# A change to a kernel

A Trainium2 kernel in raw Bass. Each change is traced through the code before it is run; then its result is given, and at the end why.

## The inputs

From the reference program:

~~~python
D_MODEL = 1024
BATCH = 1
SEQ = 512
DEPTH = 2
GRID_W = 64
CTX_LEN = 256
CONV_DIM = 512
CONV_K = 31
ML_HEADS = 4
ML_HEAD_DIM = 128
ML_DIM = ML_HEADS * ML_HEAD_DIM
ML_CHUNK = 128
MLA_HEADS = 8
QK_NOPE = 64
QK_ROPE = 32
V_HEAD = 64
Q_LORA = 768
KV_LORA = 256
ROPE_THETA = 10000.0
ROPE_FREQ = QK_ROPE // 4
MLA_SCALE = (QK_NOPE + QK_ROPE) ** -0.5
Q_BLOCK = 128
D_FF = 4 * D_MODEL
N_BRANCH = 3
LN_EPS = 1e-5
COLS = (2 * CONV_DIM, 3 * ML_DIM, ML_DIM, 4 * ML_HEADS, Q_LORA, KV_LORA, QK_ROPE, N_BRANCH * D_MODEL)
IN_SPLITS = tuple(int(s) for s in np.cumsum(COLS)[:-1])
N_IN = int(sum(COLS))
OFF_GIF = COLS[0] + COLS[1] + COLS[2]
DEPTH_2 = 1
PLE_DIM = 256
D_MIX = D_MODEL
W_GRP = D_MIX // 4
N_HEADS_GRP = 4
HEAD_DIM = W_GRP // N_HEADS_GRP
GMLP_CHUNK = 128
RGLRU_CONV = 4
RGLRU_C = 8.0
HGRN_CHUNK = 64
POOL_WINDOWS = (2, 4, 8, 16)
D_FF_2 = 2816
FFN_CONV = 3
EPS = 1e-6
COLS_A = 2 * W_GRP
COLS_B = 2 * W_GRP
COLS_C = 4 * W_GRP
COLS_D = W_GRP
OFF_B = COLS_A
def setup_inputs(seed=0):
    out = dict(first_inputs(seed))
    for name, value in second_inputs(seed + 1).items():
        if name != "x":
            out[name + "_2"] = value
    return out
def setup_inputs(seed=0):
    import zlib
    import numpy as np
    out = dict(_drawn_inputs(seed))
    spreads = {}
    factors = {'ctx': 6.951,
     'c_ctx': 6.052,
     'b_mod': 5.621,
     'b_dw': 8.0,
     'conv_norm_g': 8.0,
     'conv_norm_b': 8.0,
     'mlstm_norm_g': 8.0,
     'q_norm_g': 8.0,
     'w_uq': 8.0,
     'kv_norm_g': 8.0,
     'w_ukv': 3.712,
     'w_mla_out': 3.668,
     'b_out': 8.0,
     'b1': 8.0,
     'b2': 8.0,
     'norm1_g_2': 3.866,
     'a_ln_g_2': 128.163,
     'a_ln_b_2': 125.559,
     'b_ba_2': 154.335,
     'b_bx_2': 58.915,
     'c_norm_g_2': 86.627,
     'norm2_g_2': 13.272,
     'ffn_conv_b_2': 13.236,
     'norm3_g_2': 200.0,
     'final_g_2': 24.188,
     'a_bs_2': 17.13,
     'b_conv_b_2': 20.849,
     'd_scale_2': 13.355,
     'p_2': 8.0,
     'w_pe_2': 8.0,
     'w_pg_2': 8.0}
    for name, (base, spread) in spreads.items():
        noise = np.random.default_rng([zlib.crc32(name.encode()), seed]).standard_normal(out[name].shape)
        drawn = base * np.exp(spread * noise) if base else spread * noise
        out[name] = jnp.asarray(drawn.astype(out[name].dtype))
    for name, factor in factors.items():
        out[name] = (out[name] * factor).astype(out[name].dtype)
    return out
~~~

## The kernel

This version passes the check below. Parts that the changes do not touch are left out, as marked.

~~~python
from contextlib import ExitStack
import numpy as np
import concourse.bass as bass
from concourse import mybir
F32 = mybir.dt.float32
F32R = mybir.dt.float32r
I32 = mybir.dt.int32
ALU = mybir.AluOpType
ACT = mybir.ActivationFunctionType
AX = mybir.AxisListType
P = 128
D = 1024
# ... lines 13 to 15 left out
NTX, NT = TX // P, T // P
# ... lines 17 to 27 left out
CHUNK_ORDER = [[4, 5, 0, 1, 2, 3], [5, 4, 3, 2, 1, 0]]
# ... lines 29 to 39 left out
BRANCHES = [("mla", 2, "w_mla_out"), ("conv", 0, "w_conv_out"), ("mlstm", 1, "w_mlstm_out")]
# ... lines 41 to 43 left out
        self.sem, self.before = sem, 0
    def at(self, k):
        return self.before + k
# ... lines 47 to 61 left out
def constants():
    ident = np.eye(P, dtype=np.float32)
# ... lines 64 to 140 left out
    runs, core.runs = [], {}
    def add(name, groups, loads, body=4, split=True, looped=True, kts=None):
        before = runs[-1] if runs else None
# ... lines 144 to 148 left out
        core.runs[name] = run
# ... lines 150 to 188 left out
        for branch, b, w in BRANCHES:
# ... lines 190 to 208 left out
    core.run_list = runs
    core.n_groups = runs[-1].first + runs[-1].groups
# ... lines 211 to 239 left out
    core.loaded = max(core.loaded, min(upto, core.n_groups))
# ... lines 241 to 251 left out
def high_part(core, act, run, i, q):
    slot = landed(core, act, run, i, q)
    order = [x for x in range(run.body) if run.split[x]]
    at = order.index(q) - LEAD
    if isinstance(i, int) and i == 0 and at < 0:
        split = [r.first + g for r in core.run_list for g in range(r.groups) if r.split[g % r.body]]
        at = split.index(run.first + q) - LEAD
        if at >= 0:
            act.wait_ge(core.weights_used.sem, split[at] + 1)
    else:
        act.wait_ge(core.weights_used.sem, group_done(core, run, i - (at < 0), order[at]))
    n = run.kts[q] * P
    act.activation(core.ring_high[:, split_slot(run, q), 0:n], core.ring[:, slot, 0:n], ACT.Copy).then_inc(core.high_ready.sem, 1)
def low_part(core, pool, run, i, q):
    n = run.kts[q] * P
    high = core.ring_high[:, split_slot(run, q), 0:n]
    pool.wait_ge(core.high_ready.sem, split_count(run, i, q))
    core.nc.gpsimd.tensor_tensor(core.ring_low[:, split_slot(run, q), 0:n], core.ring[:, (run.first + q) % SLOTS, 0:n],
                                 high.bitcast(F32), ALU.subtract).then_inc(core.split_ready.sem, 1)
# ... lines 271 to 287 left out
def first_low_parts(core, pool, run):
    order = [x for x in range(run.body) if run.split[x]]
    for q in order[:LEAD]:
        low_part(core, pool, run, 0, q)
def bodies(eng, n, before=0):
# ... lines 293 to 300 left out
    at = order.index(q) + LEAD
# ... lines 302 to 305 left out
def first_high_parts(core, act, run):
    order = [x for x in range(run.body) if run.split[x]]
    for q in order[:LEAD]:
        high_part(core, act, run, 0, q)
# ... lines 310 to 313 left out
def gemm(core, f, width=T):
    return bank(core, 2 * f, width)
def product(core, pe, run, i, q, use, f, high, low, kts=KT, width=T, first=True, last=True, m=P, ready=None, cuts=None, between=None, late=0, ks=None, done=True):
# ... lines 317 to 328 left out
        for a, b, at in cuts:
# ... lines 330 to 333 left out
        for a, b, at in cuts:
# ... lines 335 to 343 left out
        mm = with_low(k)
    for k in later:
        with_high(k)
        mm = with_low(k)
    if done:
        mm.then_inc((core.weights_used if done is True else done).sem, 1)
def paired_products(core, pe, run, q, use, f, high, low, ready, width=T, cuts=None, between=None):
    n = [split_count(run, 0, q + g) for g in range(2)]
    outs = [bank(core, 2 * (f + g), 1024) for g in range(2)]
# ... lines 353 to 356 left out
        for a, b, at in cuts:
# ... lines 358 to 361 left out
        for a, b, at in cuts:
# ... lines 363 to 372 left out
        mm = with_low(0, k)
# ... lines 374 to 379 left out
        if between is not None and k in between:
# ... lines 381 to 383 left out
        mm = with_low(1, k)
# ... lines 385 to 394 left out
def view(core, at, n, width=T):
    return core.arena[:, at:at + n * width].rearrange("p (f t) -> p f t", t=width)
A_QT, A_KT, A_VA, A_SIGO = 0, 3072, 6144, 9240
# ... lines 398 to 406 left out
F_KTOK, F_MLA = 6144, 9216
# ... lines 408 to 415 left out
def col(core, name, k=0, n=1):
    return core.vec[:, core.cols[name] + k:core.cols[name] + k + n]
SHARE = 3
def setup_stage(core, a):
# ... lines 420 to 427 left out
    cleared, turned, turn_free = core.flag("rows_cleared"), core.flag("turned"), core.flag("turn_free")
# ... lines 429 to 437 left out
    def load_vectors(eng, lo, hi, loaded):
        eng.wait_ge(cleared.sem, 5)
# ... lines 440 to 454 left out
    def _(pool):
        nc.gpsimd.memset(rows, 0.0).then_inc(cleared.sem, 1)
        nc.gpsimd.memset(core.cond, 0.0).then_inc(cleared.sem, 1)
        nc.gpsimd.memset(core.ones, 1.0).then_inc(cleared.sem, 1)
        nc.gpsimd.memset(core.eps[:, 0:1], LN_EPS).then_inc(cleared.sem, 1)
        nc.gpsimd.memset(core.eps[:, 1:2], RMS_EPS).then_inc(cleared.sem, 1)
# ... lines 461 to 470 left out
    def _(act):
# ... lines 472 to 474 left out
        act.wait_ge(cleared.sem, 2)
# ... lines 476 to 481 left out
    def _(pe):
        pe.wait_ge(base_in.sem, 16)
        pe.wait_ge(cond_in.sem, 32)
        pe.transpose(cond_turn, cond_rows, core.ident[0:2 * KT, 0:2 * KT]).then_inc(cond_turned.sem, 1)
# ... lines 486 to 498 left out
        pe.wait_ge(cleared.sem, 5)
        for n in range(len(tiles)):
            pe.wait_ge(turn_free.sem, KT + n + 1)
            pe.transpose(psum(n)[:, 0:P], rows[:, n, :], core.ident).then_inc(turned.sem, 1)
# ... lines 503 to 534 left out
        mm = pe.matmul(sums[:, 4 * pair:4 * pair + 4], rows(pair), core.cond_pick, start=True, stop=True)
# ... lines 536 to 542 left out
    for at in (8, 32):
# ... lines 544 to 548 left out
class Features:
    def __init__(self, core, high, low):
        self.core, self.high, self.low = core, high, low
# ... lines 552 to 571 left out
    def wait_shared(self, eng, k):
        if k in POOL_TILES:
            eng.wait_ge(self.pool_ready.sem, self.pool_ready.at(POOL_TILES.index(k) + 1))
# ... lines 575 to 584 left out
class Modulated(Features):
# ... lines 586 to 618 left out
    def low_part(self, dve, k):
        by_act = sum(x < k for x in ACT_TILES)
        if k in ACT_TILES:
            dve.wait_ge(self.made_by_act.sem, self.made_by_act.at(by_act + 1))
        else:
            dve.wait_ge(self.made.sem, self.made.at(k + 1 - by_act))
        dve.wait_ge(self.high_made.sem, self.high_made.at(k + 1))
        dve.tensor_tensor(self.low[:, k, 0:self.w], self.tmp[:, k % 2, 0:self.w], self.high[:, k, 0:self.w].bitcast(F32),
                          ALU.subtract).then_inc(self.ready.sem, 1)
# ... lines 628 to 641 left out
        mm = pe.matmul(out[:, a:b], core.ones[rows, :], partial[rows, a:b], start=True, stop=True)
# ... lines 643 to 648 left out
        self.decay = base[:, T + 224:T + 272].rearrange("p (d h c) -> p d h c", d=2, h=4)
        self.rd, self.both = [slice(0, 4), slice(32, 36)], slice(0, 36)
GATES = T + 272
def project_stage(core, l, seam=None):
    nc, both = core.nc, l == 0
    wx = T if both else TX
    runs = {n: core.runs[f"{n}{l}"] for n in ("conv", "cq", "ckv", "small", "o", "qkv")}
# ... lines 656 to 661 left out
    cleared, gate_step, log_ready, rows_turned, row_step, args_ready, row_exp, cols_turned = (core.flag("gates_" + n) for n in (
# ... lines 663 to 666 left out
    chunks = lambda c: slice(c * P, (c + 1) * P)
# ... lines 668 to 670 left out
    qt, kt, sigo = view(core, A_QT, 4), view(core, A_KT, 4), view(core, A_SIGO, 4)
# ... lines 672 to 696 left out
    def _(pool):
# ... lines 698 to 704 left out
        nc.gpsimd.memset(rows[gates.both], 0.0).then_inc(cleared.sem, 1)
        nc.gpsimd.memset(core.gates[gates.both, 0:T + 32], 0.0).then_inc(cleared.sem, 1)
# ... lines 707 to 769 left out
    def _(act):
# ... lines 771 to 783 left out
        for n, (name, g) in enumerate(order):
# ... lines 785 to 805 left out
            elif name == "qkv" and g < 4:
                act.activation(qt[:, g, 0:w], src, ACT.Identity, bias=col(core, f"b_qkv{l}", g)).then_inc(free[f].sem, 1)
            elif name == "qkv" and g < 8:
# ... lines 809 to 811 left out
                act.activation(kt[:, g - 4, 0:w], src, ACT.Identity, bias=kb[:, g - 4:g - 3], scale=ks).then_inc(free[f].sem, 1)
# ... lines 813 to 834 left out
            elif (name, g) == ("o", 3):
# ... lines 836 to 842 left out
                act.wait_ge(cleared.sem, cleared.at(2))
# ... lines 844 to 854 left out
            elif (name, g) == ("qkv", 8):
                act.wait_ge(cols_turned.sem, cols_turned.at(1))
                for d in range(2):
                    for half in range(2):
                        act.activation(gates.colv[:, d, 2 * half:2 * half + 2], turned[half][:, :, :, gates.rd[d]], ACT.Copy)
                    act.activation(gates.decay[:, d].rearrange("p h c -> p (h c)"), fades[d], ACT.Copy)\
                        .then_inc(core.flag("gates_cols_copied").sem, 1)
    @block.vector
    def _(dve):
# ... lines 864 to 897 left out
        def gate_rows():
# ... lines 899 to 915 left out
            for d in range(2):
                for c in range(NT):
                    row(nc.vector.tensor_tensor_scan(back(rows[rd[d], B_, chunks(c)], d), rows[rd[d], W_, 0:P],
                                                     back(rows[rd[d], F_, chunks(c)], d), 0.0, ALU.mult, ALU.add))
# ... lines 920 to 922 left out
            for j in range(NT):
                for d in range(2):
                    c = CHUNK_ORDER[d][j]
# ... lines 926 to 928 left out
                    k = row(nc.vector.tensor_tensor_scan(back(maximum[rd[d], chunks(c)].bitcast(F32R), d), back(rows[rd[d], G, chunks(c)], d),
                                                         back(rows[rd[d], G, chunks(c)], d), mrow[rd[d], 12:13], ALU.max, ALU.max))
# ... lines 931 to 987 left out
    for flag, k in ((squared, 8), (half_summed, 1), (spread_summed, 1), (spread_copied, 2), (totals_ready, 1), (logged, 2), (rstd_step, 10),
                    (scaled, 8), (cleared, 2), (gate_step, 4), (log_ready, 1), (rows_turned, 1), (row_step, core.gate_rows),
# ... lines 990 to 997 left out
    def add(self, x, n, before=0):
# ... lines 999 to 1003 left out
    def __init__(self, core, rstd, half, squares, count=D, name="token"):
        self.core, self.rstd, self.half, self.squares, self.count = core, rstd, half, squares, count
# ... lines 1006 to 1009 left out
        pe.matmul(self.squares, self.core.ones, self.core.square_sum, start=True, stop=True).then_inc(self.summed.sem, 1)
# ... lines 1011 to 1029 left out
def attention_stage(core, l):
# ... lines 1031 to 1040 left out
    at = NT * MLA_HEADS * VH
# ... lines 1042 to 1049 left out
    s = {n: core.flag("at_" + n) for n in (
        "projected", "kr_step", "kr_rotated", "kr_copied", "raw_copied", "rope_step", "q_rotated", "even_copied", "odd_copied",
        "v_copied", "v_copied_by_act", "scored", "max_ready", "exp_ready", "recip_ready", "turned", "copied", "copied_by_act",
# ... lines 1053 to 1063 left out
    steps = ["kr", "perm0", "perm1", "k0", "k1", "k2", "k3"] + [f"v{t}" for t in range(NT - 1)]
# ... lines 1065 to 1069 left out
    def at_group(kind, n):
        g = HEAD_GROUPS[l].index((kind, n))
        return g // 4, g % 4
    def projected(eng, name):
        if name in last_use:
            eng.wait_ge(core.weights_used.sem, group_done(core, run, *at_group(*last_use[name])))
        else:
            eng.wait_ge(s["projected"].sem, s["projected"].at(steps.index(name) + 1))
# ... lines 1078 to 1085 left out
    mod_steps = list(range(0, tiles, 2))
# ... lines 1087 to 1092 left out
    def _(pe):
# ... lines 1094 to 1112 left out
        def conv_sums(tiles):
            spread_sums(core, pe, lambda g: gemm(core, 3), list(enumerate(tiles)), lambda g: True, lambda g: True)\
# ... lines 1115 to 1150 left out
        def score(n):
# ... lines 1152 to 1164 left out
            mm.then_inc(s["scored"].sem, 1)
# ... lines 1166 to 1183 left out
        for n in range(tiles):
# ... lines 1185 to 1193 left out
            for i, k in enumerate(key_tiles(n)):
                mm = pe.transpose(turn[:, k * P:(k + 1) * P], probs[j][:, i * P:(i + 1) * P], core.ident)
            mm.then_inc(s["turned"].sem, 1)
            if j:
# ... lines 1198 to 1200 left out
                for e in range(2):
                    x = 2 * (m % 2) + e
                    mm = pe.matmul(turn[e * VH:(e + 1) * VH, NT * P:(NT + 1) * P], small_recip[:, x:x + 1].to_broadcast([P, VH]),
                                   core.ident, start=True, stop=True)
# ... lines 1205 to 1207 left out
            if n in mod_steps:
                b = mod_steps.index(n)
# ... lines 1210 to 1291 left out
    def _(dve):
# ... lines 1293 to 1309 left out
        def maximum(n):
            dve.wait_ge(s["scored"].sem, s["scored"].at(n + 1))
# ... lines 1312 to 1352 left out
        for n in range(tiles):
# ... lines 1354 to 1365 left out
            if n in mod_steps:
                b = mod_steps.index(n)
# ... lines 1368 to 1385 left out
    for name, k in (("projected", len(steps)), ("kr_step", 2), ("kr_rotated", 1), ("kr_copied", MLA_HEADS), ("raw_copied", 2),
                    ("rope_step", 4), ("q_rotated", 2), ("even_copied", 8), ("odd_copied", 8), ("v_copied", 3), ("v_copied_by_act", 3),
                    ("scored", tiles), ("max_ready", tiles), ("exp_ready", tiles), ("recip_ready", tiles // 2), ("turned", tiles),
# ... lines 1389 to 1391 left out
def mlstm_stage(core, l):
    nc, both = core.nc, l == 0
    qt, kt, sigo = view(core, A_QT, 4), view(core, A_KT, 4), view(core, A_SIGO, 4)
    va = va_view(core)
    mla, mla_out = core.free[:, F_MLA:F_MLA + 4 * T].rearrange("p (f t) -> p f t", t=T), view(core, A_MLA, 4)
    ktok = core.free[:, F_KTOK:F_KTOK + NT * 512].rearrange("p (n h e) -> p n h e", h=4, e=P)
    maxima, ones = core.maxima.rearrange("p (h t) -> p h t", t=T), core.round_ones
    pr = [core.free[:, 3072 + 512 * i:3584 + 512 * i].rearrange("p (h t) -> p h t", t=P) for i in range(2)]
    kw = [core.free[:, 4096 + 512 * i:4608 + 512 * i].rearrange("p (h e) -> p h e", e=P) for i in range(2)]
    inter = core.free[:, 5120:5636].rearrange("p (g e) -> p g e", e=258)
    at = R_CQ
# ... lines 1403 to 1407 left out
    colv, decay, rd = gates.colv, gates.decay, gates.rd
# ... lines 1409 to 1411 left out
    state = [take(516).rearrange("p (h e) -> p h e", e=129) for _ in range(2)]
# ... lines 1413 to 1418 left out
    ident, late = core.picks[:, 0, :], core.picks[:, 1, :]
    corner = [(ident, late), (late, ident)]
    steps = [(d, CHUNK_ORDER[d][j], both or CHUNK_ORDER[d][j] < NTX) for j in range(NT) for d in range(2)]
    n_steps = len(steps)
    outs = [n for n, (d, c, out) in enumerate(steps) if out]
    out_no = {n: k for k, n in enumerate(outs)}
    last_out = {steps[n][1]: n for n in outs}
    fresh = {n: n != last_out[steps[n][1]] for n in outs}
    ntk = NT if both else NTX
    complete = sorted(last_out, key=lambda c: last_out[c])
# ... lines 1429 to 1438 stand in the diff
    pair_of = lambda b: core.ps[:, b * 512:(b + 2) * 512].rearrange("p (g e) -> p g e", e=512)[:, :, 0:258]
    chunks = lambda c: slice(c * P, (c + 1) * P)
    heads_of_act = (1, 2)
    counted, averaged = [0], [0]
    def moments(dve, chunks_done):
        for c in chunks_done:
            dve.wait_ge(s["out_added"].sem, s["out_added"].at(pool_steps[last_out[c]]))
            for h in range(4):
                counted[0] += 1
                nc.vector.bn_stats(six[:, c, h, :], hs[:, c, h, :]).then_inc(s["counted"].sem, 1)
        for c in chunks_done:
            for h in range(4):
                averaged[0] += 1
                dve.wait_ge(s["counted"].sem, s["counted"].at(averaged[0]))
# ... lines 1453 to 1455 left out
    def _(pe):
        def turn_keys(n):
# ... lines 1458 to 1464 stand in the diff
                pe.wait_ge(s["v_copied"].sem, s["v_copied"].at(h - 1))
            for n in range(NT):
                mm = pe.transpose(v_tiles[h % 2][:, chunks(n)], vt_view(core, h)[:, chunks(n)], core.ident)
            mm.then_inc(s["v_turned"].sem, 1)
        for n in range(NT):
# ... lines 1470 to 1481 stand in the diff
                pe.matmul(bank(core, 0, 512)[:, h * P:(h + 1) * P], kt[:, h, chunks(c)], qt[:, h, chunks(c)],
                          start=True, stop=True)
# ... lines 1484 to 1486 left out
            if k == 0:
                pe.wait_ge(s["maxima_ready"].sem, s["maxima_ready"].at(4))
            pe.matmul(above, ones[rd[d], :], maxima[rd[d], :, chunks(c)], start=False, stop=True, skip_group_check=True)\
                .then_inc(s["scored"].sem, 1)
        pe.wait_ge(s["cleared"].sem, s["cleared"].at(3))
# ... lines 1492 to 1506 stand in the diff
            if out:
                k = out_no[n]
                pe.wait_ge(s["p_ready"].sem, s["p_ready"].at(k + 1))
                if k:
                    pe.wait_ge(s["num_ready"].sem, s["num_ready"].at(k))
                for h in range(4):
                    mm = pe.matmul(head_of(4, h), pr[k % 2][:, h, :], va[:, c, h, :], start=True, stop=True)
# ... lines 1514 to 1524 stand in the diff
            d, c, _ = steps[n]
            k = out_no[n]
            act.wait_ge(s["scored"].sem, s["scored"].at(k + 1))
            if k >= 2:
                act.wait_ge(s["attended"].sem, s["attended"].at(k - 1))
            for h in range(4):
                act.activation(pr[k % 2][:, h, :], bank(core, 1, 512)[:, h * P:(h + 1) * P], ACT.Exp, scale=-1.0,
                               bias=colv[:, d, 0, c, h:h + 1]).then_inc(s["decay_ready"].sem, 1)
        if 0 in out_no:
            decays(0)
        for n, (d, c, out) in enumerate(steps):
            if out:
                act.wait_ge(s["products"].sem, s["products"].at(n + 1))
                if out_no[n]:
                    act.wait_ge(s["num_ready"].sem, s["num_ready"].at(out_no[n]))
                for h in range(4):
                    act.activation(inter[:, h // 2, h % 2 * 129:h % 2 * 129 + 129], head_of(2, h), ACT.Copy,
# ... lines 1542 to 1560 stand in the diff
            pool.wait_ge(s["den_step"].sem, s["den_step"].at(3 * (k + 1)))
            values, recip = num[k % 2][:, :, 0:P], den[k % 2][:, 8:12].unsqueeze(2).to_broadcast([P, 4, P])
            if fresh[n]:
                nc.gpsimd.tensor_tensor(hs[:, c], values, recip, ALU.mult).then_inc(added.sem, 1)
            else:
# ... lines 1566 to 1579 stand in the diff
            nc.vector.tensor_copy(core.picks[:, i, :], source).then_inc(s["picks_ready"].sem, 1)
# ... lines 1581 to 1587 stand in the diff
            nc.vector.tensor_tensor(pr[k % 2], bank(core, 0, 512).rearrange("p (h t) -> p h t", t=P), pr[k % 2],
                                    ALU.mult).then_inc(s["p_ready"].sem, 1)
        def advance(n):
# ... lines 1591 to 1597 stand in the diff
            dve.wait_ge(s["attended"].sem, s["attended"].at(k + 1))
            dve.wait_ge(s["inter_scaled"].sem, s["inter_scaled"].at(4 * k + 4))
            if k >= 2:
                dve.wait_ge(s["out_added"].sem, s["out_added"].at(pool_steps[outs[k - 2]]))
            nc.vector.tensor_tensor(num[k % 2].rearrange("p h e -> p (h e)").rearrange("p (g e) -> p g e", e=258), inter,
                                    pair_of(4), ALU.add).then_inc(s["num_ready"].sem, 1)
        def denominator(n):
            d, c, _ = steps[n]
            k, step = out_no[n], s["den_step"]
# ... lines 1607 to 1610 left out
            nc.vector.tensor_tensor(r[:, 4:8], r[:, 0:4], colv[:, d, 3, c, :], ALU.max).then_inc(step.sem, 1)
            dve.wait_ge(step.sem, step.at(3 * k + 2))
            nc.vector.reciprocal(r[:, 8:12], r[:, 4:8]).then_inc(step.sem, 1)
# ... lines 1614 to 1620 stand in the diff
                probs(n + 1)
            if out:
                denominator(n)
            moments(dve, stat_after[n])
    core.head_norm = HeadNorm(core, l, s, hs, mean_var, shift, sigo, mla, mla_out, ntk, len(outs), n_steps, pool_steps[outs[-1]],
                              heads_of_act, lambda dve: moments(dve, stat_late))
class HeadNorm:
    def __init__(self, core, l, s, hs, mean_var, shift, sigo, mla, mla_out, ntk, n_outs, n_steps, n_added, of_act, late_moments):
        self.core, self.l, self.s, self.hs, self.mean_var, self.shift, self.sigo = core, l, s, hs, mean_var, shift, sigo
        self.mla, self.mla_out, self.ntk, self.n_outs, self.n_steps, self.n_added = mla, mla_out, ntk, n_outs, n_steps, n_added
        self.of_act, self.late_moments, self.turns = of_act, late_moments, (0, 1, 3, 2)
        self.copied = core.flag("ml_attention_copied")
    def banks_free(self, pe):
        s, no = self.s, self.n_outs
# ... lines 1635 to 1645 stand in the diff
            act.wait_ge(self.copied.sem, self.copied.at(min(k - 2, 4)))
    def free_low(self, dve, k):
        if k == 0:
            dve.wait_ge(self.s["num_ready"].sem, self.s["num_ready"].at(self.n_outs))
# ... lines 1650 to 1656 stand in the diff
        s, v = self.s, self.mean_var
        act.activation(self.core.small[:, 63:64], self.core.eps[:, 0:1], ACT.Sqrt)
        act.wait_ge(s["averaged"].sem, s["averaged"].at(self.ntk * 4))
        act.activation(v[:, 0:self.ntk, :, 1], v[:, 0:self.ntk, :, 1], ACT.Sqrt, bias=self.core.eps[:, 0:1])\
            .then_inc(s["root_ready"].sem, 1)
        act.wait_ge(s["shifted"].sem, s["shifted"].at(1))
        for h in self.of_act:
            for c in range(self.ntk):
                act.activation(self.hs[:, c, h, :], self.hs[:, c, h, :], ACT.Identity, scale=v[:, c, h, 1:2],
                               bias=self.shift[:, c, h:h + 1]).then_inc(s["scaled_by_act"].sem, 1)
    def scale(self, dve):
        s, vector, v = self.s, self.core.nc.vector, self.mean_var[:, 0:self.ntk]
# ... lines 1669 to 1672 left out
        vector.scalar_tensor_tensor(self.shift[:, 0:self.ntk], v[:, :, :, 0], -1.0, v[:, :, :, 1], ALU.mult, ALU.mult)\
            .then_inc(s["shifted"].sem, 1)
        for h in (0, 3):
            for c in range(self.ntk):
                z = self.hs[:, c, h, :]
                vector.tensor_scalar(z, z, v[:, c, h, 0:1], v[:, c, h, 1:2], ALU.subtract, ALU.mult).then_inc(s["scaled"].sem, 1)
    def turn(self, pe, use):
        s, free = self.s, self.core.tile_free
        for i, h in enumerate(self.turns):
            done, k = (s["scaled_by_act"], self.of_act.index(h)) if h in self.of_act else (s["scaled"], (0, 3).index(h))
            pe.wait_ge(done.sem, done.at(self.ntk * (k + 1)))
# ... lines 1684 to 1687 left out
            for c in range(self.ntk):
                mm = pe.transpose(gemm(self.core, i % 2)[:, c * P:(c + 1) * P], self.hs[:, c, h, :], self.core.ident)
            mm.then_inc(s["h_turned"].sem, 1)
    def gate(self, dve):
        s, w = self.s, self.ntk * P
        for i, h in enumerate(self.turns):
            dve.wait_ge(s["h_turned"].sem, s["h_turned"].at(i + 1))
            self.core.nc.vector.scalar_tensor_tensor(self.sigo[:, h, 0:w], gemm(self.core, i % 2, w), col(self.core, f"ml_g{self.l}", h),
                                                     self.sigo[:, h, 0:w], ALU.mult, ALU.mult).then_inc(s["h_gated"].sem, 1)
    def passed(self):
# ... lines 1698 to 1706 stand in the diff
def merge_stage(core, l):
    nc, both = core.nc, l == 0
    w = T if both else TX
    runs = [core.runs[f"{n} branch{l}"] for n, _, _ in BRANCHES]
    branches = [{"mla": view(core, A_MLA, 4), "conv": conv_view(core), "mlstm": view(core, A_SIGO, 4)}[n] for n, _, _ in BRANCHES]
# ... lines 1712 to 1751 left out
    def _(act):
# ... lines 1753 to 1755 left out
        for b, run in enumerate(runs):
            if b:
                first_high_parts(core, act, run)
# ... lines 1759 to 1761 left out
            for i, last in bodies(act, 4, 1 if b == 0 else 0):
                for f in range(2):
# ... lines 1764 to 1766 left out
                    at = core.cols[f"b_gates{l}"] + 8 * BRANCHES[b][1] + f
# ... lines 1768 to 1781 left out
        high_part(core, act, run_out, 0, 0)
        for k in range(3, 6):
            round_merged(k)
        high_part(core, act, run_out, 0, 1)
# ... lines 1786 to 1835 left out
def scale_residual(core, act, l, g, bias, spans, after=None):
# ... lines 1837 to 1849 left out
def add_total(core, dve, k, w, x_ready, before=0):
# ... lines 1851 to 1858 left out
class Seam:
    def __init__(self, core, l, following, ranges, tiles, cols, gains, spans, first_gain, first_bias):
        self.core, self.nc, self.l, self.following, self.ranges = core, core.nc, l, following, ranges
# ... lines 1862 to 1884 left out
        at = 5 * 512 + TC if j == 2 else 7 * 512 + 8 * j
# ... lines 1886 to 1925 left out
    def spread(self, pe, h):
        self.wait(pe, "chain", 1 + 8 * (h + 1))
        for i, t in enumerate(self.tokens[h]):
            mm = pe.matmul(self.wide_root(h)[:, i * P:(i + 1) * P], self.cols[:, 8 * 5 + t:8 * 5 + t + 1].to_broadcast([P, P]),
                           self.core.ident, start=True, stop=True, skip_group_check=True)
        mm.then_inc(self.s["spread"].sem, 1)
    def wait_features(self, pe, h, k):
        if h == 0 and k in self.by_pool:
            self.wait(pe, "pool_ready", self.by_pool.index(k) + 1)
# ... lines 1935 to 1978 left out
        at = 1 + 8 * h
# ... lines 1980 to 2053 left out
    def low(self, eng, h, k):
        if h == 0 and k in self.by_dve:
            self.wait(eng, "made", self.by_dve.index(k) + 1)
# ... lines 2057 to 2073 left out
    def make_low_by_pool(self, pool):
        run = self.core.runs[self.following]
        low_part(self.core, pool, run, 0, 0)
        self.low(pool, 0, self.by_pool[0])
        low_part(self.core, pool, run, 0, 1)
        for k in self.by_pool[1:]:
            self.low(pool, 0, k)
    def finish(self, act, k):
        for h, (a, b) in enumerate(self.ranges):
            if h == 0 and k in self.by_dve:
                self.wait(act, "made", self.by_dve.index(k) + 1)
# ... lines 2085 to 2087 left out
    def finish_by_dve(self, dve, k):
# ... lines 2089 to 2093 left out
        else:
            self.wait(dve, "made", self.by_dve.index(k) + 1)
# ... lines 2096 to 2105 left out
class TokenSquares:
    def __init__(self, core, seam, rstd, cols):
        self.core, self.nc, self.seam, self.rstd = core, core.nc, seam, rstd
# ... lines 2109 to 2153 left out
    def spread(self, pe):
        self.wait(pe, "step", 6)
        for t in range(NTX):
            mm = pe.matmul(self.wide[:, t * P:(t + 1) * P], self.exact[:, t:t + 1].to_broadcast([P, P]), self.core.ident, start=True,
# ... lines 2158 to 2167 left out
def out_mlp_stage(core, l, seam):
# ... lines 2169 to 2269 left out
    def _(act):
# ... lines 2271 to 2274 left out
        for k in range(KT):
            g = k + LEAD
            if g < KT:
                high_part(core, act, run_out, g // 4, g % 4)
# ... lines 2279 to 2474 left out
    core.mix = s_view(core, S_MIX, 8)
    levels = core.arena[:, S_CONST:S_CONST + 8 * P].bitcast(I32)
    core.levels = levels.rearrange("p (l t) -> p l t", t=P)
    core.pool_inv = s_view(core, S_CONST + 8 * P, 2)
    at = [S_SCRATCH]
# ... lines 2480 to 2483 left out
    core.xb = take(2 * (TX + XB_PAD)).rearrange("p (f t) -> p f t", f=2)
    core.xd = take(2 * (TX + POOL_PAD)).rearrange("p (f t) -> p f t", f=2)
    core.diag = take(6 * P).rearrange("p (m e) -> p m e", e=P)
    core.ws = take(4 * P).rearrange("p (h s) -> p h s", s=P)
    core.bs = take(4 * P)[0:1, :]
    core.take = take
def mixer_stage(core, a, seam):
# ... lines 2491 to 2540 left out
    cleared, diag_clear, loaded = f("pads2_cleared"), f("diag_clear"), f("second_loaded")
# ... lines 2542 to 2549 left out
    ws_turned, ws_masked, v_turned, v_copied, mixed, gmlp_done = (f("gmlp_" + n) for n in ("ws_turned", "ws_masked", "turned", "copied",
# ... lines 2551 to 2558 left out
    at = {}
# ... lines 2560 to 2562 left out
    def _(dve):
# ... lines 2564 to 2682 left out
        dve.wait_ge(cleared.sem, cleared.at(1))
# ... lines 2684 to 2747 left out
    def _(pool):
# ... lines 2749 to 2753 left out
        nc.gpsimd.memset(att, 0.0).then_inc(cleared.sem, 1)
        steps = [0]
        def link(ins):
            steps[0] += 1
            ins.then_inc(pool_step.sem, 1)
            pool.wait_ge(pool_step.sem, pool_step.at(steps[0]))
# ... lines 2760 to 2948 left out
    def _(act):
# ... lines 2950 to 2969 left out
        for i in range(run.groups):
# ... lines 2971 to 3040 left out
            if i in (13, 14):
                act.wait_ge(v_turned.sem, v_turned.at(i - 12))
# ... lines 3043 to 3091 left out
def out2_stage(core):
# ... lines 3093 to 3104 left out
    def _(pe):
        high, low = split.operands()
        def ready(k):
            pe.wait_ge(mix_split.sem, mix_split.at(MIX_ORDER.index(k) + 1))
# ... lines 3109 to 3137 left out
def ffn_stage(core):
# ... lines 3139 to 3146 left out
    cleared, tap = core.flag("ffn_pads_clear"), core.flag("ffn_tap")
# ... lines 3148 to 3166 left out
    def _(pool):
        pool.wait_ge(used.sem, group_done(core, core.runs["out2"], 1, 3))
        nc.gpsimd.memset(padded[:, :, :, 0:FFN_PAD], 0.0).then_inc(cleared.sem, 1)
# ... lines 3170 to 3212 left out
    def _(dve):
# ... lines 3214 to 3216 left out
        dve.wait_ge(cleared.sem, cleared.at(1))
# ... lines 3218 to 3396 left out
    core.square_sum = core.space(core.all, "square_sum", TX)
    core.p_input = a["p_2"][0, 0].rearrange("(n p) c -> p n c", p=P)
# ... lines 3399 to 3409 left out
        core.u = core.u3
# ... lines 3411 to 3420 left out
def build(nc, a, out):
    core = Core()
    core.nc = nc
    with ExitStack() as ctx:
# ... lines 3425 to 3434 left out
        core.flag, core.retire = signal, retire
        core.weights_landed = [ctx.enter_context(nc.semaphore(f"weights_landed{s}")) for s in range(SLOTS)]
        core.weights_used, core.high_ready, core.split_ready = signal("weights_used"), signal("high_parts_ready"), signal("weights_split")
        core.tile_free = [signal(f"product_tile{f}_free") for f in range(4)]
        core.ps = ctx.enter_context(nc.psum_tensor("ps", [P, 8 * 512], F32))[:, :]
        core.ring = sb("weight_ring", [P, SLOTS, SLOT])
        core.ring_high, core.ring_low = (ctx.enter_context(nc.sbuf_tensor(f"weights_{part}", [P, LEAD, SLOT], F32R))
                                         for part in ("high", "low"))
        x = sb("x_features", [P, KT * T])
        core.x = x[:, :].rearrange("p (f t) -> p f t", t=T)
# ... lines 3445 to 3450 left out
        core.block = blocks.enter_context(nc.Block())
# ... lines 3452 to 3454 left out
        core.space, core.features, core.all = space, features, ctx
        core.base = sb("constants", [P, N_BASE])[:, :]
        core.ident, core.late, core.halves = (core.base[:, n * P:(n + 1) * P] for n in range(3))
        core.misc = core.base[:, 3 * P:]
        core.cond_pick = core.misc[:, 4 * P:4 * P + 4]
        core.ones = sb("ones", [P, P])[:, :]
        core.eps = sb("eps", [P, 4])[:, :]
        core.vec = sb("vectors", [P, 9 * P])[:, :]
        core.mod = [sb(f"modulation{l}", [P, 48, 2])[:, :, :] for l in range(DEPTH)]
        core.cond = sb("conditions", [P, KT, COND_ROWS])[:, :, :]
        core.small = sb("small", [P, 64])[:, :]
        core.gated_bias = core.small[:, 32:48].rearrange("p (f j) -> p f j", j=2)
        core.row_tiles = vector_rows(a)
        core.cols = {}
# ... lines 3469 to 3476 left out
        core.loaded = 0
        core.rope_input, core.rope_loaded, core.rope_weights = a["rope"], signal("rope_loaded"), signal("rope_weights_landed")
        plan_weights(core, a)
        with ExitStack() as layers:
# ... lines 3481 to 3489 left out
            for l in range(DEPTH):
                w, late = (T, TX) if l == 0 else (TX, TX)
                with ExitStack() as branches:
                    core.conv = space(branches, f"conv{l}", ARENA - A_CONV)
                    with ExitStack() as outer:
# ... lines 3495 to 3503 left out
                        core.picks = outer.enter_context(nc.sbuf_tensor(f"triangles{l}", [P, 2, P], F32R))[:, :, :]
# ... lines 3505 to 3558 left out
~~~

## The check

Each version is built for the chip and then run in the instruction-level simulator with its race detector on. The run must end, and the outputs must be finite and agree with the reference within bounds. A version can fail by a data race, a semaphore race, a deadlock, NaN or inf, wrong values, a read of memory that it has not written, or a refusal by the build. The simulator fills memory that was never written with NaN and refuses most reads of bytes that still belong to an earlier tile.

## Change 1, to the kernel above

~~~diff
--- before.py
+++ after.py
@@ -1429,10 +1429,16 @@
     stat_after = {n: [c for c in complete if last_out[c] == n - 2] for n in range(n_steps)}
     stat_late = [c for c in complete if last_out[c] >= n_steps - 2]
     pool_steps = {n: sum(1 if fresh[x] else 2 for x in outs if x <= n) for n in outs}
+    n_lead, n_updates = outs[0], n_steps - 2
+    update_bank = lambda n: (6, 4, 0, 2)[n] if n < n_lead else 6
+    weighted = lambda n: (kw + pr)[n] if n < n_lead else kw[n % 2]
+    updated = lambda n: min(n, n_updates)
+    turn_order = [CHUNK_ORDER[d][j] for j in range(NT // 2) for d in range(2)]
     s = {n: core.flag("ml_" + n) for n in (
         "k_turned", "k_copied", "v_turned", "v_copied", "cleared", "picks_ready", "maxima_ready", "scored", "decay_ready", "p_ready",
         "kw_ready", "products", "attended", "inter_scaled", "num_ready", "state_ready", "den_step", "out_added", "counted", "averaged",
         "root_ready", "std_ready", "shifted", "scaled", "scaled_by_act", "h_turned", "h_gated")}
+    branch, weights_after = core.runs[f"{BRANCHES[0][0]} branch{l}"], (n_lead + 1, n_lead + 3)
     k_banks = [bank(core, i, 512) for i in range(4)]
     v_tiles = [gemm(core, 2 + i) for i in range(2)]
     head_of = lambda b, h: bank(core, b + h // 2, 258)[:, h % 2 * 129:h % 2 * 129 + 129]
@@ -1458,7 +1464,7 @@
             if n >= 4:
                 pe.wait_ge(s["k_copied"].sem, s["k_copied"].at(n - 3))
             for h in range(4):
-                mm = pe.transpose(k_banks[n % 4][:, h * P:(h + 1) * P], kt[:, h, chunks(n)], core.ident)
+                mm = pe.transpose(k_banks[n % 4][:, h * P:(h + 1) * P], kt[:, h, chunks(turn_order[n])], core.ident)
             mm.then_inc(s["k_turned"].sem, 1)
         def turn_values(h):
             if h >= 2:
@@ -1470,12 +1476,16 @@
             turn_keys(n)
             if n < 4:
                 turn_values(n)
-        pe.wait_ge(s["k_copied"].sem, s["k_copied"].at(NT))
         pe.wait_ge(s["v_copied"].sem, s["v_copied"].at(4))
-        pe.wait_ge(s["picks_ready"].sem, s["picks_ready"].at(3))
+        if not n_lead:
+            pe.wait_ge(s["k_copied"].sem, s["k_copied"].at(NT))
         def score(n):
             d, c, _ = steps[n]
             k = out_no[n]
+            if k == 0:
+                pe.wait_ge(s["picks_ready"].sem, s["picks_ready"].at(3))
+                if n_lead:
+                    pe.wait_ge(s["state_ready"].sem, s["state_ready"].at(4 * (n_lead - 1)))
             if k:
                 pe.wait_ge(s["p_ready"].sem, s["p_ready"].at(k))
             for h in range(4):
@@ -1492,15 +1502,19 @@
         if outs[0] == 0:
             score(0)
         for n, (d, c, out) in enumerate(steps):
-            if n:
-                pe.wait_ge(s["state_ready"].sem, s["state_ready"].at(4 * n))
+            if n_lead and n == 2:
+                pe.wait_ge(s["k_copied"].sem, s["k_copied"].at(NT))
+            if n >= n_lead and n:
+                pe.wait_ge(s["state_ready"].sem, s["state_ready"].at(4 * updated(n)))
                 if n - 1 in out_no:
                     pe.wait_ge(s["inter_scaled"].sem, s["inter_scaled"].at(4 * out_no[n - 1] + 4))
-            pe.wait_ge(s["kw_ready"].sem, s["kw_ready"].at(n + 1))
+            if n < n_updates:
+                pe.wait_ge(s["kw_ready"].sem, s["kw_ready"].at(n + 1))
             for h in range(4):
                 if out:
-                    pe.matmul(head_of(2, h), qt[:, h, chunks(c)], state[d][:, h, :], start=True, stop=True)
-                mm = pe.matmul(head_of(6, h), kw[n % 2][:, h, :], va[:, c, h, :], start=True, stop=True)
+                    mm = pe.matmul(head_of(2, h), qt[:, h, chunks(c)], state[d][:, h, :], start=True, stop=True)
+                if n < n_updates:
+                    mm = pe.matmul(head_of(update_bank(n), h), weighted(n)[:, h, :], va[:, c, h, :], start=True, stop=True)
             mm.then_inc(s["products"].sem, 1)
             if n + 1 in out_no:
                 score(n + 1)
@@ -1514,11 +1528,11 @@
                 mm.then_inc(s["attended"].sem, 1)
     @block.scalar
     def _(act):
-        first_high_parts(core, act, core.runs[f"{BRANCHES[0][0]} branch{l}"])
         for h in range(4):
             act.wait_ge(s["v_turned"].sem, s["v_turned"].at(h + 1))
             act.activation(va[:, :, h, 0:P], v_tiles[h % 2].rearrange("p (n e) -> p n e", e=P), ACT.Copy)\
                 .then_inc(s["v_copied"].sem, 1)
+        for h in range(4):
             act.activation(maxima[gates.both, h, :], gates.maximum[gates.both, :], ACT.Copy,
                            scale=core.misc[gates.both, h * P:h * P + 1]).then_inc(s["maxima_ready"].sem, 1)
         def decays(n):
@@ -1542,19 +1556,21 @@
                                    scale=colv[:, d, 1, c, h:h + 1]).then_inc(s["inter_scaled"].sem, 1)
             if n + 1 in out_no:
                 decays(n + 1)
+            if n in weights_after:
+                high_part(core, act, branch, 0, weights_after.index(n))
     @block.gpsimd
     def _(pool):
         for d in range(2):
             nc.gpsimd.memset(state[d], 0.0).then_inc(s["cleared"].sem, 1)
-        first_low_parts(core, pool, core.runs[f"{BRANCHES[0][0]} branch{l}"])
-        pool.wait_ge(s["v_turned"].sem, s["v_turned"].at(4))
         nc.gpsimd.memset(va[:, :, :, P:P + 1], 1.0).then_inc(s["cleared"].sem, 1)
         def weigh_keys(n):
             d, c, _ = steps[n]
-            if n >= 2:
-                pool.wait_ge(s["products"].sem, s["products"].at(n - 1))
+            if n >= max(n_lead, 2):
+                pool.wait_ge(s["products"].sem, s["products"].at(n - n_lead + 1 if n < n_lead + 2 else n - 1))
+            if n < 2 or n < n_lead:
+                pool.wait_ge(s["k_copied"].sem, s["k_copied"].at(turn_order.index(c) + 1))
             w = colv[:, d, 2, c, :].unsqueeze(2).to_broadcast([P, 4, P])
-            nc.gpsimd.tensor_tensor(kw[n % 2], ktok[:, c], w, ALU.mult).then_inc(s["kw_ready"].sem, 1)
+            nc.gpsimd.tensor_tensor(weighted(n), ktok[:, c], w, ALU.mult).then_inc(s["kw_ready"].sem, 1)
         def divide(n):
             d, c, _ = steps[n]
             k, added = out_no[n], s["out_added"]
@@ -1566,14 +1582,16 @@
                 nc.gpsimd.tensor_tensor(values, values, recip, ALU.mult).then_inc(added.sem, 1)
                 pool.wait_ge(added.sem, added.at(pool_steps[n] - 1))
                 nc.gpsimd.tensor_tensor(hs[:, c], hs[:, c], values, ALU.add).then_inc(added.sem, 1)
+        for n in range(max(n_lead, 2)):
+            weigh_keys(n)
         pool.wait_ge(s["k_copied"].sem, s["k_copied"].at(NT))
-        for n in range(2):
-            weigh_keys(n)
-        for n in range(n_steps):
-            if n + 2 < n_steps:
+        for n in range(max(n_lead, 2) - 2, n_steps):
+            if n + 2 < n_updates:
                 weigh_keys(n + 2)
             if n in out_no:
                 divide(n)
+            if n in weights_after:
+                low_part(core, pool, branch, 0, weights_after.index(n))
     @block.vector
     def _(dve):
         for i, source in enumerate((core.ident, core.late)):
@@ -1581,7 +1599,7 @@
         nc.vector.tensor_copy(ones[gates.both, :], core.ones[gates.both, :]).then_inc(s["picks_ready"].sem, 1)
         for n in range(NT):
             dve.wait_ge(s["k_turned"].sem, s["k_turned"].at(n + 1))
-            nc.vector.tensor_copy(ktok[:, n].rearrange("p h e -> p (h e)"), k_banks[n % 4]).then_inc(s["k_copied"].sem, 1)
+            nc.vector.tensor_copy(ktok[:, turn_order[n]].rearrange("p h e -> p (h e)"), k_banks[n % 4]).then_inc(s["k_copied"].sem, 1)
         def probs(n):
             k = out_no[n]
             dve.wait_ge(s["decay_ready"].sem, s["decay_ready"].at(4 * k + 4))
@@ -1591,7 +1609,7 @@
             d, c, _ = steps[n]
             dve.wait_ge(s["products"].sem, s["products"].at(n + 1))
             for h in range(4):
-                nc.vector.scalar_tensor_tensor(state[d][:, h, :], state[d][:, h, :], decay[:, d, h, c:c + 1], head_of(6, h),
+                nc.vector.scalar_tensor_tensor(state[d][:, h, :], state[d][:, h, :], decay[:, d, h, c:c + 1], head_of(update_bank(n), h),
                                                ALU.mult, ALU.add).then_inc(s["state_ready"].sem, 1)
         def numerator(n):
             k = out_no[n]
@@ -1614,7 +1632,8 @@
         if 0 in out_no:
             probs(0)
         for n, (d, c, out) in enumerate(steps):
-            advance(n)
+            if n < n_updates:
+                advance(n)
             if out:
                 numerator(n)
             if n + 1 in out_no:
@@ -1635,11 +1654,11 @@
         pe.wait_ge(s["p_ready"].sem, s["p_ready"].at(no))
         pe.wait_ge(s["inter_scaled"].sem, s["inter_scaled"].at(4 * no))
         pe.wait_ge(s["num_ready"].sem, s["num_ready"].at(no))
-        pe.wait_ge(s["state_ready"].sem, s["state_ready"].at(4 * self.n_steps))
+        pe.wait_ge(s["state_ready"].sem, s["state_ready"].at(4 * (self.n_steps - 2)))
     def free_high(self, act, k):
         s, w = self.s, self.ntk * P
         if k == 0:
-            act.wait_ge(s["kw_ready"].sem, s["kw_ready"].at(self.n_steps))
+            act.wait_ge(s["kw_ready"].sem, s["kw_ready"].at(self.n_steps - 2))
         if 2 <= k < 6:
             act.activation(self.mla_out[:, k - 2, 0:w], self.mla[:, k - 2, 0:w], ACT.Copy).then_inc(self.copied.sem, 1)
         if k >= 3:
@@ -1650,7 +1669,7 @@
     def free_branch(self, act):
         s = self.s
         act.wait_ge(self.copied.sem, self.copied.at(4))
-        act.wait_ge(s["state_ready"].sem, s["state_ready"].at(4 * self.n_steps))
+        act.wait_ge(s["state_ready"].sem, s["state_ready"].at(4 * (self.n_steps - 2)))
         act.wait_ge(s["den_step"].sem, s["den_step"].at(3 * self.n_outs))
         act.wait_ge(s["out_added"].sem, s["out_added"].at(self.n_added))
     def scale_by_act(self, act):
@@ -1698,9 +1717,9 @@
         s, no, ntk, n_steps = self.s, self.n_outs, self.ntk, self.n_steps
         self.copied.passed(4)
         for name, k in (("k_turned", NT), ("k_copied", NT), ("cleared", 3), ("v_turned", 4), ("v_copied", 4), ("picks_ready", 3),
-                        ("maxima_ready", 4), ("scored", no), ("decay_ready", 4 * no), ("p_ready", no), ("kw_ready", n_steps),
+                        ("maxima_ready", 4), ("scored", no), ("decay_ready", 4 * no), ("p_ready", no), ("kw_ready", n_steps - 2),
                         ("products", n_steps), ("attended", no), ("inter_scaled", 4 * no), ("num_ready", no),
-                        ("state_ready", 4 * n_steps), ("den_step", 3 * no), ("out_added", self.n_added), ("counted", 4 * ntk),
+                        ("state_ready", 4 * (n_steps - 2)), ("den_step", 3 * no), ("out_added", self.n_added), ("counted", 4 * ntk),
                         ("averaged", 4 * ntk), ("root_ready", 1), ("std_ready", 1), ("shifted", 1), ("scaled", 2 * ntk),
                         ("scaled_by_act", 2 * ntk), ("h_turned", 4), ("h_gated", 4)):
             s[name].passed(k)
~~~

### Trace

1. The hunks in order.
   - Setup adds `n_lead`, `n_updates`, `update_bank`, `weighted`, `updated`, `turn_order` and `weights_after`.
   - `turn_keys(n)` transposes chunk `turn_order[n]` of `kt` instead of chunk `n`.
   - PE moves its `k_copied` and `picks_ready` waits, adds a `state_ready` wait in `score`, and skips the key product for the last two steps.
   - ACT drops `first_high_parts`, splits its loop of four into two, and calls `high_part` after steps in `weights_after`.
   - Pool drops `first_low_parts` and the `v_turned` wait, and `weigh_keys` now waits on a partial `k_copied` and writes `weighted(n)`.
   - DVE copies turn `n` into `ktok[:, turn_order[n]]`, `advance` reads `update_bank(n)` and skips the last two steps.
   - `HeadNorm` and `passed` use `n_steps - 2` for `kw_ready` and `state_ready`.

2. Concrete sizes. SEQ 512 and CTX_LEN 256 with P = 128 give NTX = 4 and NT = 6. `steps` runs j = 0..5 with d = 0, 1, so `n_steps` = 12 and the chunks are 4, 5, 5, 4, 0, 3, 1, 2, 2, 1, 3, 0. At l = 0 all steps are out, so `n_lead` = 0 and `n_updates` = 10. At l = 1 only chunks below 4 are out, so `outs[0]` = 4 and `n_lead` = 4.

3. The last updates. Steps 10 and 11 are the last of directions 0 and 1, so no later step reads those states. On PE, `mm` is still bound there, since both are out and the state product now assigns it. DVE increments `state_ready` 4 × 10 = 40 times and Pool increments `kw_ready` 10 times. `passed` uses 40 and 10, and `updated(n)` caps the PE wait at 40. Those counts agree.

4. PSUM banks at l = 1. `update_bank` gives 6, 4, 0, 2 for n = 0..3, each pair holding four heads. Banks 4 to 7 held `v_tiles`; `s["v_copied"].at(4)` closes them. Banks 0 to 3 held `k_banks`; for n = 2 PE waits `k_copied` at NT first. Then `score(4)` writes bank 0, which `advance(2)` read: the wait `4 * (n_lead - 1)` = 12 covers it. Step 4 writes `head_of(2)`, and `state_ready` at 16 covers `advance(3)`.

5. Weighted keys at l = 1. `(kw + pr)[n]` uses kw[0], kw[1], pr[0], pr[1]. `decays(4)` writes pr[0] only after `scored` 1, which PE issues after its step 3 products; matmuls complete in program order. `weigh_keys(4)` waits `products` at 4 − 4 + 1 = 1 and reuses kw[0]; n = 5 waits 2; n = 6 waits 5. At l = 0, n = 2 waits 1. Each reuse follows its reader.

6. Is every chunk in `turn_order`? The expression is `[CHUNK_ORDER[d][j] for j in range(NT // 2) for d in range(2)]` with `CHUNK_ORDER = [[4, 5, 0, 1, 2, 3], [5, 4, 3, 2, 1, 0]]`.
   - j = 0 gives 4, 5.
   - j = 1 gives 5, 4.
   - j = 2 gives 0, 3.

   The list is [4, 5, 5, 4, 0, 3]. It has six entries, so its length suits `range(NT)`, but 4 and 5 stand twice and chunks 1 and 2 are absent. An order meeting in the middle would visit each chunk once, but both directions start with both context chunks, and this list does not.

7. Consequence for contents. DVE writes `ktok` at 4, 5, 5, 4, 0, 3. No printed line of this stage writes `ktok[:, 1]` or `ktok[:, 2]`. `weigh_keys(6)` reads `ktok[:, 1]` and `weigh_keys(7)` reads `ktok[:, 2]`. Those bytes are in `core.free` at `F_KTOK`; whether another stage wrote them lies in lines left out. They would be stale or unwritten, and the state carried past steps 6 and 7 would be wrong either way.

8. Consequence for ordering, at l = 0. Pool runs `for n in range(max(n_lead, 2)): weigh_keys(n)`, that is n = 0 and 1.
   - n = 0, c = 4: it waits `k_copied` at `turn_order.index(4) + 1` = 1, then reads `ktok[:, 4]`.
   - n = 1, c = 5: it waits `k_copied` at 2, then reads `ktok[:, 5]`.

   DVE's third copy writes `ktok[:, 5]` again and its fourth writes `ktok[:, 4]` again. Each waits only for `k_turned` at 3 or 4.

9. Does anything hold those two copies behind Pool's reads? `k_turned` 3 and 4 come from PE, whose `turn_keys(2)` and `turn_keys(3)` precede any `kw_ready` wait. Between them PE runs `turn_values`, whose `v_copied` wait depends on ACT. ACT's `v_copied` loop waits only for `v_turned`. Pool's increment `kw_ready` is read by PE only after all the turns. So no chain leads from the read to the rewrite. In the other direction, the waits at 1 and 2 do not cover copies 4 and 3. The earlier text waited `k_copied` at NT before its first `weigh_keys`; the new text has that wait after the loop. The read and the rewrite are unordered: a data race on `ktok`. That the values would be equal does not order the accesses. The engines run in parallel and synchronize only through semaphores, as the Trainium skill says in "Trainium Architecture — The Big Picture".

10. The same at l = 1. `weigh_keys` n = 0..3 use chunks 4, 5, 5, 4, with waits 1, 2, 2, 1; all can overlap the second copies. The race repeats there.

11. The removed Pool wait. The `va` memset of column P no longer follows `v_turned` 4. ACT writes columns 0 to P of a head right after that head's turn, and the byte sets differ. Consumers wait `cleared` at 3 before products. What the `va` bytes held before this stage is in lines left out, so this stays open and is not needed for the verdict.

12. Weights moved. ACT calls `high_part` and Pool `low_part` for q = 0, 1 after steps 1 and 3 at l = 0, and 5 and 7 at l = 1. Pool's wait on `high_ready` follows ACT's progress; ACT at step 3 needs `products` 4 and `num_ready` 3. These need `kw_ready` 4, which Pool issued before its own step 3, and `numerator` needs `out_added` of `outs[k - 2]`, an earlier divide. No cycle shows.

13. Weighing. Every schedule leaves the second copies of chunks 4 and 5 unordered with the first Pool reads, in the first mLSTM pass of layer 0. The missing chunks 1 and 2 are met later, at steps 6 and 7, as unwritten bytes or as wrong values. The race is therefore met first, and the forecast is a data race on `ktok` between DVE's `tensor_copy` and Pool's `tensor_tensor`.

Verdict before the run: it fails with a data race (chance of passing: 3 in 100).

### Result

The version failed with a data race.

~~~text
RaceCondition: Single-core race (core 0)
WRITE(arena) without proper synchronization with prior op READ(arena) which is PE instruction #2951, but this WRITE is only synchronized with PE instructions through #2945.
Prior Instruction I-5565 :  PE Matmult out=[dt.float32@ps_set+2176:[[4096, 128], [1, 128]]] in=[dt.float32@constants_set:[[900, 128], [1, 128]], dt.float32@arena_set+6272:[[12312, 128], [1, 128]]] start_tensor_calc=True stop_tensor_calc=True is_transpose=True tile_size=(128, 128) tile_position=(0, 0) 
Current Instruction I-6056 :  PL Memset out=[dt.float32@arena_set+6272:[[12312, 128], [129, 6], [774, 4]]] mode=Const constant=1065353216  update:S[at_conv_centered_74]++1
~~~

## Trying a fix

Pool's memset of column P of `va` starts at arena 6272 = `A_VA` + 128. The prior read is PE's transpose from arena 6272 into `ps` 2176 = 4 * 512 + 128: chunk 1 of head 0 in `turn_values`. The turned values therefore share bytes with `va`, contrary to step 11. The change removed Pool's `v_turned` wait at 4, so the write is ordered only through PE #2945, not #2951. All four heads must be turned before this memset. Behind it stand the repeated 4 and 5 and missing 1 and 2 of `turn_order`; each chunk is needed once, by first use. At `n_lead` = 4, PE also no longer waits for `state_ready` before steps 2 and 3, so `advance` must itself wait for the update two steps earlier, whose state it reads.

~~~diff
--- before.py
+++ after.py
@@ -1434,5 +1434,5 @@
     weighted = lambda n: (kw + pr)[n] if n < n_lead else kw[n % 2]
     updated = lambda n: min(n, n_updates)
-    turn_order = [CHUNK_ORDER[d][j] for j in range(NT // 2) for d in range(2)]
+    turn_order = list(dict.fromkeys(c for _, c, _ in steps))
     s = {n: core.flag("ml_" + n) for n in (
         "k_turned", "k_copied", "v_turned", "v_copied", "cleared", "picks_ready", "maxima_ready", "scored", "decay_ready", "p_ready",
@@ -1563,4 +1563,5 @@
         for d in range(2):
             nc.gpsimd.memset(state[d], 0.0).then_inc(s["cleared"].sem, 1)
+        pool.wait_ge(s["v_turned"].sem, s["v_turned"].at(4))
         nc.gpsimd.memset(va[:, :, :, P:P + 1], 1.0).then_inc(s["cleared"].sem, 1)
         def weigh_keys(n):
@@ -1609,4 +1610,6 @@
             d, c, _ = steps[n]
             dve.wait_ge(s["products"].sem, s["products"].at(n + 1))
+            if 2 <= n < n_lead:
+                dve.wait_ge(s["state_ready"].sem, s["state_ready"].at(4 * (n - 1)))
             for h in range(4):
                 nc.vector.scalar_tensor_tensor(state[d][:, h, :], state[d][:, h, :], decay[:, d, h, c:c + 1], head_of(update_bank(n), h),
~~~

The restored wait puts the memset after every value transpose, and PE's turns need nothing from Pool, so no cycle forms. `turn_order` becomes 4, 5, 0, 3, 1, 2, which fits the early `k_copied` counts and fills all six chunks. The waits at 4 and 8 in `advance` count only DVE's own earlier increments. No total changes. The main risk is the moved weight splitting, or earlier users of `core.free`, whose ordering partly rests on left-out lines. Chance of passing: 84 in 100.

The patched version passed the check.

The run bears out the patch as a whole; the patched version was not run on a chip. The wait at 4 cures the reported fault. The `turn_order` and `advance` hunks were not tested alone. "head 0" likely holds but guesses at the unprinted `vt_view`: `v_tiles[h % 2]` alone allows h = 0 or 2. "contrary to step 11" is too strong, since step 11 left open what the bytes of `va` held. What is given up: the first `weigh_keys` now also stand behind all four value turns, though the printed lines require that only of the memset.

## Why change 1 failed

The kernel before change 1 ran `pool.wait_ge(s["v_turned"].sem, s["v_turned"].at(4))` before this Memset, and the change deleted it. The deciding rule is stated in "Trainium Architecture — The Big Picture" of the Trainium skill: engines synchronize only through semaphores, so a write over bytes another engine still reads needs a wait. A chip could be harmed too, since a value overwritten by 1.0 before its transpose is wrong; not run.

The trace in hindsight. The verdict, a data race, was right. The forecast of step 13 named another place than the one reported, `ktok` between DVE and Pool. Step 11 had the real place and let it go: "the byte sets differ" compares column P of `va` with ACT's writes and leaves out PE's read. Its "not needed for the verdict" set aside the fault that was reported. Its "columns 0 to P" should end at P − 1 (`0:P`). Step 13's "The race is therefore met first" is not borne out: the Memset precedes `weigh_keys` on Pool and is what was reported.

Steps 6 to 10 name a separate fault, [4, 5, 5, 4, 0, 3]; no run shows it alone. The patched version lacks it: `dict.fromkeys` gives 4, 5, 0, 3, 1, 2. Step 4 checks the banks but not the states: at l = 1 only DVE's program order, and no semaphore wait, put `advance(2)` and `advance(3)` after the updates two steps earlier, whose results they read. The patched version waits there; no run shows whether the missing wait alone would fail.

To carry over. When a change deletes a semaphore wait before a write to a view into a shared arena, find who last reads or writes the bytes beneath that view under other names, not only who writes and uses the view itself.
